# A change to a kernel

A Trainium2 kernel in Tile. Each change is traced through the code before it is run; then its result is given, and at the end why.

## The inputs

From the reference program:

~~~python
D_MODEL = 2048
BATCH = 1
SEQ = 256
DEPTH = 2
HEAD_DIM = 128
ROPE_THETA = 500000.0
ROPE_DIM = HEAD_DIM // 4
N_MEM = 256
X_HEADS = 4
MOBA_HEADS = 8
MOBA_BLOCK = 256
MOBA_TOPK = 3
MOBA_QCHUNK = 32
NSA_HEADS = 8
NSA_GROUPS = 2
NSA_CMP_LEN = 32
NSA_CMP_STRIDE = 16
NSA_SEL_LEN = 64
NSA_TOPK = 16
NSA_WINDOW = 512
NSA_QCHUNK = 64
WIN_QBLOCK = 128
RET_HEADS = 8
RET_DK = 256
RET_DV = 512
RET_CHUNK = 128
RET_THETA = 10000.0
D_FF = 5632
CONV_WIDTH = 3
N_EVEN = (DEPTH + 1) // 2
N_ODD = DEPTH // 2
RMS_EPS = 1e-6
NEG = -1e30
FORCE = 1e9
AB_SIZES = (MOBA_HEADS * HEAD_DIM,) * 3 + (NSA_HEADS * HEAD_DIM,) + (NSA_GROUPS * HEAD_DIM,) * 6 + (NSA_HEADS * 3,)
AB_COLS = sum(AB_SIZES)
C_SIZES = (RET_HEADS * RET_DK,) * 2 + (RET_HEADS * RET_DV,) * 2
C_COLS = sum(C_SIZES)
kernel_name = 'hybrid_moba_nsa_retention_convffn'
~~~

The reference program's inputs, by name, type and shape:

~~~text
x: float32 [1, 256, 2048]
mem: float32 [1, 256, 2048]
positions: int32 [1, 256]
norm_mix: float32 [2, 2048]
norm_cross: float32 [2, 2048]
norm_ffn: float32 [2, 2048]
norm_mem: float32 [2048]
norm_final: float32 [2048]
w_in_ab: float32 [1, 2048, 5656]
cmp_pe_k: float32 [1, 32, 128]
cmp_w1_k: float32 [1, 4096, 128]
cmp_w2_k: float32 [1, 128, 128]
cmp_pe_v: float32 [1, 32, 128]
cmp_w1_v: float32 [1, 4096, 128]
cmp_w2_v: float32 [1, 128, 128]
w_out_ab: float32 [1, 2048, 2048]
w_in_c: float32 [1, 2048, 12288]
ret_gn: float32 [1, 8, 512]
w_out_c: float32 [1, 4096, 2048]
w_q_x: float32 [2, 2048, 512]
w_kv_x: float32 [2, 2048, 1024]
w_o_x: float32 [2, 512, 2048]
w_up: float32 [2, 2048, 11264]
conv_w: float32 [2, 3, 11264]
conv_b: float32 [2, 11264]
w_down: float32 [2, 5632, 2048]
~~~

## The kernel

This version passes the check below.

~~~python
from contextlib import ExitStack
from collections import deque
from itertools import chain
import numpy as np
import concourse.bass as bass
import concourse.tile as tile
from concourse import mybir
from concourse._compat import with_exitstack
from concourse.masks import make_identity
F32 = mybir.dt.float32
F32R = mybir.dt.float32r
BF16 = mybir.dt.bfloat16
I32 = mybir.dt.int32
AF = mybir.ActivationFunctionType
ALU = mybir.AluOpType
AX = mybir.AxisListType
P = 128
S = 256
D = 2048
ND = D // P
EPS = 1e-6
NEG = -1e30
D_FF = 5632
NFF = D_FF // P
RET_HEADS = 8
FFN_CHUNKS = (6, 6, 8, 8, 8, 8)
MAGIC = 12582912.0
PAR, PAR_END = {}, 0
for _name, _n in (("mix", 32), ("cross", 32), ("mem", 16), ("ffn", 32), ("gn", 32), ("pe_k", 32),
                  ("pe_v", 32), ("conv0", 352), ("conv1", 352)):
    PAR[_name] = (PAR_END, PAR_END + _n)
    PAR_END += _n
def cols(c0, c1, n):
    return [(c, n) for c in range(c0, c1, n)]
WIDTHS = {
    "w_in_ab": cols(0, 2048, 256) + cols(2048, 3072, 512) + cols(3072, 5376, 256) + [(5376, 280)],
    "w_in_c": cols(0, 4096, 256) + cols(4096, 12288, 512),
    "w_up": cols(0, 2 * D_FF, 256),
    "w_q_x": cols(0, 512, 256),
    "w_kv_x": cols(0, 512, 256) + [(512, 512)],
    "w_out_ab": cols(0, D, 512),
    "w_out_c": cols(0, D, 512),
    "w_o_x": cols(0, D, 512),
    "w_down": cols(0, D, 512),
}
PI_IN = 3.1415925
def pieces(value, n, bits, top):
    out, rest, q = [], float(value), float(top)
    for _ in range(n):
        p = np.floor(rest / q) * q
        out.append(float(p))
        rest -= p
        q /= 2.0**bits
    out.append(float(np.float32(rest)))
    return out
@with_exitstack
def hybrid_kernel(ctx: ExitStack, tc: tile.TileContext, a, out):
    nc = tc.nc
    pe, act, dve, pool = nc.tensor, nc.scalar, nc.vector, nc.gpsimd
    sb = ctx.enter_context(tc.tile_pool(name="sb", bufs=1))
    ps = ctx.enter_context(tc.tile_pool(name="ps", bufs=1, space=bass.MemoryType.PSUM))
    count = [0]
    def new(shape, dt=F32, tag=None, bufs=1):
        count[0] += 1
        name = f"t{count[0]}"
        return sb.tile(shape, dt, name=name, tag=tag or name, bufs=bufs)
    def work(shape=(P, S), tag="w", bufs=12):
        return new(list(shape), F32, tag, bufs)
    def long():
        return new([P, 512], F32, "long", 9)
    def small(n):
        return new([P, n], F32, "small", 12)
    def acc_tile():
        count[0] += 1
        return ps.tile([P, 2, 512], F32, name=f"acc{count[0]}", tag="acc", bufs=2)
    def bank():
        count[0] += 1
        return ps.tile([P, 512], F32, name=f"bank{count[0]}", tag="bank", bufs=4)
    def slab_tile():
        return new([P, 2 * S], F32R, "xs", 32)
    ident = new([P, P])
    make_identity(nc, ident)
    ones = new([P, P])
    pool.memset(ones, 1.0)
    eps = new([P, 1])
    pool.memset(eps, EPS)
    ident_bf = new([P, P], BF16)
    stack = new([P, 32])
    def raw_tile():
        return new([P, 1024], F32, "raw", 4)
    par = new([P, PAR_END])
    def load_par(eng, *names):
        c0, c1 = PAR[names[0]][0], PAR[names[-1]][1]
        eng.dma_start(par[:, c0:c1], a["par"][:, c0:c1])
    def gain(name):
        return par[:, PAR[name][0] : PAR[name][1]]
    conv = [gain(f"conv{l}").rearrange("p (i j) -> p i j", i=4) for l in range(2)]
    def slabs4(name, i, dst, eng):
        eng.dma_start(dst, a[name][:, i * 4 * S : (i + 1) * 4 * S].rearrange("p (s t) -> p s t", t=S))
    class Norm:
        def __init__(self):
            self.sq = new([P, 8], F32, "sq", 2)
        def add(self, t, g):
            junk = new([P, 512], F32, "p", 7)
            act.activation(junk, part(t, g), AF.Square, accum_out=self.sq[:, 4 * t + g : 4 * t + g + 1])
        def column(self, c=None):
            v = small(2)
            dve.tensor_reduce(v, self.sq.rearrange("p (t i) -> p t i", t=2), axis=AX.X, op=ALU.add)
            self.c = rsqrt_of(v, D, c)
            return self.c
        def row_steps(self):
            self.r = new([P, S], F32, "rstd", 2)
            self.column()
            yield
            yield
            act.activation(self.r, on_rows(self.c), AF.Copy)
    def rsqrt_col(sums, n):
        b = bank()
        for t in range(2):
            pe.matmul(b[:, t : t + 1], sums[:, t * P : (t + 1) * P], ones[:, 0:1], start=True, stop=True)
        return rsqrt_of(b[:, 0:2], n)
    def rsqrt_of(sums, n, r=None):
        v = small(2)
        dve.tensor_scalar(v, sums, 1.0 / n, EPS, op0=ALU.mult, op1=ALU.add)
        i = new([P, 2], I32, "smalli", 4)
        dve.tensor_scalar(i, v.bitcast(I32), 1, None, op0=ALU.logical_shift_right)
        r = r.bitcast(I32) if r is not None else new([P, 2], I32, "rcol", 4)
        dve.tensor_scalar(r, i, -1.0, 1597463007.0, op0=ALU.mult, op1=ALU.add)
        r = r.bitcast(F32)
        dve.tensor_scalar_mul(v, v, -0.5)
        for _ in range(3):
            q = small(2)
            dve.tensor_mul(q, r, r)
            dve.tensor_mul(q, q, v)
            dve.scalar_tensor_tensor(r, q, 1.5, r, op0=ALU.add, op1=ALU.mult)
        return r
    def on_rows(col):
        b = bank()
        for t in range(2):
            pe.matmul(b[:, t * P : (t + 1) * P], col[:, t : t + 1].to_broadcast([P, P]), ident, start=True, stop=True)
        return b[:, 0:S]
    def xhat_hi(x, h, gcol):
        act.activation(x[:, 0:S], h, AF.Copy, scale=gcol)
    def xhat_lo(x, h, gcol):
        dve.scalar_tensor_tensor(x[:, S:], h, gcol, x[:, 0:S].bitcast(F32), op0=ALU.mult, op1=ALU.subtract)
    def xhat(h, gcol):
        x = slab_tile()
        xhat_hi(x, h, gcol)
        xhat_lo(x, h, gcol)
        return x
    def split(src):
        x = slab_tile()
        act.activation(x[:, 0:S], src, AF.Copy)
        dve.tensor_sub(x[:, S:], src, x[:, 0:S].bitcast(F32))
        return x
    class Weight:
        def __init__(self, name, k, layer=0):
            self.flat, self.k = a[name][layer], k
        def part(self, s, m, c0, ncol):
            o = self.k * c0 + s * P * ncol
            return self.flat[o : o + P * m * ncol].rearrange("(p f) -> p f", p=P)
    def weights(w, s0, ns, c0, ncol):
        per = 1024 // ncol
        for r0 in range(0, ns, per):
            m = min(per, ns - r0)
            raw, hi, lo = raw_tile(), new([P, 1024], F32R, "whi", 4), new([P, 1024], F32R, "wlo", 4)
            nc.sync.dma_start(raw[:, 0 : m * ncol], w.part(s0 + r0, m, c0, ncol))
            act.activation(hi[:, 0 : m * ncol], raw[:, 0 : m * ncol], AF.Copy)
            dve.tensor_sub(lo[:, 0 : m * ncol], raw[:, 0 : m * ncol], hi[:, 0 : m * ncol].bitcast(F32))
            for i in range(m):
                yield hi[:, i * ncol : (i + 1) * ncol], lo[:, i * ncol : (i + 1) * ncol]
    def product_b(w, xs, c0, evac, s0=0, n=2):
        run(product_b_steps(weights(w, s0, len(xs), c0, 2 * P), xs, evac), n=n)
    side = deque()
    def pump(n=2):
        for g in [side[i] for i in range(min(n, len(side)))]:
            if next(g, run) is run:
                side.remove(g)
    def run(*gens, n=2):
        gens = list(gens)
        while gens:
            for g in list(gens):
                if next(g, run) is run:
                    gens.remove(g)
                pump(n)
    def product_b_steps(ws, xs, evac, step=4, n=None, turn=True):
        acc = acc_tile()
        n = n or len(xs)
        for i, k0 in enumerate(range(0, n, step)):
            ks = range(k0, min(k0 + step, n))
            parts = [next(ws) for _ in ks]
            last = ks[-1] == n - 1
            kj = [(k, j) for k in ks for j in range(2)]
            jk = [(k, j) for j in range(2) for k in ks]
            def upper(order, end):
                for k, j in order:
                    pe.matmul(acc[:, j, :], parts[k - k0][0][:, j * P : (j + 1) * P], xs[k], start=(k == 0),
                              stop=(end and k == n - 1))
            def lower(order, end):
                for k, j in order:
                    pe.matmul(acc[:, j, 0:S], parts[k - k0][1][:, j * P : (j + 1) * P], xs[k][:, 0:S], start=False,
                              stop=(end and k == n - 1))
            if turn and i % 2:
                lower(kj, False)
                upper(jk if last else kj, last)
            else:
                upper(kj, False)
                lower(jk if last else kj, last)
            if not last:
                yield
        for j in range(2):
            evac(j, acc[:, j, :])
    def product_a(w, xs, c0, ncol, evac, n=2):
        run(product_a_steps(w, xs, c0, ncol, evac), n=n)
    def product_a_steps(w, xs, c0, ncol, evac, s0=0, ws=None, n=None):
        n = n or len(xs)
        ws = ws or weights(w, s0, n, c0, ncol)
        acc = acc_tile()
        for k in range(n):
            hi, lo = next(ws)
            for t in range(2):
                o = acc[:, t, 0:ncol]
                xh = xs[k][:, t * P : (t + 1) * P]
                xl = xs[k][:, S + t * P : S + (t + 1) * P]
                pe.matmul(o, xh, hi, start=(k == 0), stop=False)
                pe.matmul(o, xh, lo, start=False, stop=False)
                pe.matmul(o, xl, hi, start=False, stop=(k == n - 1))
            if k % 2 and k < n - 1:
                yield
        for t in range(2):
            evac(t, acc[:, t, 0:ncol])
    def halves(acc):
        t = work()
        act.activation(t, acc[:, S:], AF.Copy)
        u = work()
        dve.tensor_add(u, acc[:, 0:S], t)
        return u
    def into(dst, acc, row):
        dve.tensor_mul(dst, halves(acc), row)
    res = [new([P, D]) for _ in range(2)]
    def part(t, g):
        return res[t][:, 512 * g : 512 * g + 512]
    def feed(norm, xs, gains):
        def turn(g):
            yield
            yield
            for s in range(4 * g, 4 * g + 4):
                b = bank()
                for t in range(2):
                    pe.transpose(b[:, t * P : (t + 1) * P], res[t][:, s * P : (s + 1) * P], ident)
                xs[s] = xhat(b[:, 0:S], gains[:, s : s + 1])
        def f(g):
            for t in range(2):
                norm.add(t, g)
            side.append(turn(g))
        return f
    w_ab = Weight("w_in_ab", D)
    xs_mix = []
    x_in = [long().rearrange("p (s t) -> p s t", t=S) for _ in range(ND // 2)]
    held = [[], []]
    ready = [deque(), deque()]
    first = [product_b_steps(iter(ready[i].popleft, None), xs_mix, lambda j, acc, i=i: held[i].append(halves(acc)),
                             step=2, n=ND) for i in range(2)]
    cst, cmask, tri_f, posi = new([P, 4]), new([P, 2, 16]), work((P, P)), new([P, S], I32, "w", 12)
    def load_x(p):
        nc.sync.dma_start(x_in[p].rearrange("p s t -> p (s t)"), a["x"][:, 2 * p * S : (2 * p + 2) * S])
    def load_rows(t, g):
        nc.sync.dma_start(part(t, g), a["rows"][t * P : (t + 1) * P, 512 * g : 512 * g + 512])
    engines = {mybir.EngineType.Activation, mybir.EngineType.DVE, mybir.EngineType.PE}
    with tc.manual_schedule(engines=engines):
        act.activation(new([P, 1]), eps, AF.Copy, scale=eps)
        load_par(nc.sync, "mix")
        for p in range(ND // 2):
            i, c = p // 2, slice(p % 2 * 512, p % 2 * 512 + 512)
            if p % 2 == 0:
                raws = [raw_tile() for _ in range(2)]
                his = [new([P, 1024], F32R, "whi", 4) for _ in range(2)]
                los = [new([P, 1024], F32R, "wlo", 4) for _ in range(2)]
            if p < 4:
                load_x(p)
            for q in range(2):
                if p < 4 or p % 2 == 0:
                    d = c if p < 4 else slice(0, 1024)
                    nc.sync.dma_start(raws[q][:, d], w_ab.part(4 * i, 4, 4096 + 256 * q, 256)[:, d])
            if p == 3:
                for x in range(4, 8):
                    load_x(x)
            if p in (4, 6):
                for g in range(2):
                    load_rows(p // 2 - 2, g)
            for s in (2 * p, 2 * p + 1):
                xs_mix.append(slab_tile())
                xhat_hi(xs_mix[s], x_in[p][:, s % 2, :], gain("mix")[:, s : s + 1])
            if p == 0:
                dve.tensor_copy(his[0][:, c], raws[0][:, c])
            for s in (2 * p, 2 * p + 1):
                xhat_lo(xs_mix[s], x_in[p][:, s % 2, :], gain("mix")[:, s : s + 1])
            for q in range(2):
                if p or q:
                    act.activation(his[q][:, c], raws[q][:, c], AF.Copy)
                dve.tensor_sub(los[q][:, c], raws[q][:, c], his[q][:, c].bitcast(F32))
                ready[q].extend((his[q][:, k : k + 256], los[q][:, k : k + 256]) for k in range(c.start, c.stop, 256))
            for g in first:
                next(g, None)
            if p == 3:
                for t in (cst, cmask.rearrange("p t n -> p (t n)"), tri_f, posi.bitcast(F32), gain("cross"), gain("conv0")):
                    dve.memset(t[:, 0:1], 0.0)
    col = new([P, 2])
    row = new([P, S], F32, "rstd", 2)
    kcv = [long().rearrange("p (g n) -> p g n", g=2) for _ in range(2)]
    tri = new([P, P], BF16)
    def setup_steps():
        load_par(pool, "cross", "pe_v")
        pool.dma_start(tri_f, a["c_tri"])
        dve.tensor_copy(tri, tri_f)
        dve.tensor_copy(ident_bf, ident)
        dve.tensor_reduce(stack, ident.rearrange("p (q c) -> p c q", c=32), axis=AX.X, op=ALU.add)
        pool.dma_start(cmask, a["c_cmask"])
        yield
        load_par(pool, "conv0", "conv1")
    sin_l, cos_l = {}, {}
    def angle_steps(l, posi=None):
        posi = new([P, S], I32, "w", 12) if posi is None else posi
        pool.dma_start(posi, a["positions"][0].partition_broadcast(P))
        yield
        yield
        x, y, k = work(), work(), work()
        dve.tensor_copy(k, posi)
        dve.tensor_scalar_mul(x, k, cst[:, 1 - l : 2 - l])
        for period, parts in ((two_pi * 4096, pieces(two_pi * 4096, 6, 7, 256.0)),
                              (two_pi, pieces(two_pi, 4, 7, 2.0**-4))):
            dve.tensor_scalar(k, x, 1.0 / period, MAGIC, op0=ALU.mult, op1=ALU.add)
            dve.tensor_scalar(k, k, MAGIC, None, op0=ALU.subtract)
            for i, c in enumerate(parts):
                dve.scalar_tensor_tensor(x, k, -c, x, op0=ALU.mult, op1=ALU.add)
                if i % 3 == 2:
                    yield
        dve.tensor_scalar(y, x, np.pi / 2, -two_pi, op0=ALU.is_gt, op1=ALU.mult)
        dve.scalar_tensor_tensor(y, x, np.pi / 2, y, op0=ALU.add, op1=ALU.add)
        for src, dst in ((x, sin_l), (y, cos_l)):
            dve.tensor_scalar(src, src, PI_IN, -PI_IN, op0=ALU.min, op1=ALU.max)
            dst[l] = new([P, S]) if l else new([P, S], F32, "k", 12)
            act.activation(dst[l], src, AF.Sin)
    two_pi = 2.0 * np.pi
    pool.dma_start(cst, a["c_cols"])
    def softmax(s, spans, scale=1.0, gate=None):
        p = new([P, 512], F32, "p", 7)
        nm, sm, r = small(2), small(2), small(2)
        for t, (c0, c1) in enumerate(spans):
            dve.tensor_reduce(nm[:, t : t + 1], s[:, c0:c1], axis=AX.X, op=ALU.max, negate=True)
        if scale != 1.0:
            dve.tensor_scalar_mul(nm, nm, scale)
        for t, (c0, c1) in enumerate(spans):
            act.activation(p[:, c0:c1], s[:, c0:c1], AF.Exp, bias=nm[:, t : t + 1], scale=scale,
                           accum_out=sm[:, t : t + 1])
        dve.reciprocal(r, sm)
        if gate is not None:
            dve.tensor_mul(r, r, gate)
        for t, (c0, c1) in enumerate(spans):
            dve.tensor_scalar_mul(p[:, c0:c1], p[:, c0:c1], r[:, t : t + 1])
        return p
    def transposed(p, blocks, width):
        b = bank()
        for i, (t, kb) in enumerate(blocks):
            c = t * width + kb * P
            pe.transpose(b[:, i * P : (i + 1) * P], p[:, c : c + P], ident)
        n = len(blocks) * P
        pt = new([P, 512], F32, "p", 7)
        act.activation(pt[:, 0:n], b[:, 0:n], AF.Copy)
        return pt
    CAUSAL = ((0, P), (P, 3 * P))
    def causal(q, k, gate=None):
        s = bank()
        pe.matmul(s[:, 0:P], q[:, 0:P], k[:, 0:P], start=True, stop=False)
        pe.matmul(s[:, 0:P], ident_bf, tri, start=False, stop=True)
        pe.matmul(s[:, P : 3 * P], q[:, P:], k, start=True, stop=False)
        pe.matmul(s[:, 2 * P : 3 * P], ident_bf, tri, start=False, stop=True)
        return softmax(s, CAUSAL, 1.0, gate)
    def causal_t(p):
        return transposed(p, [(0, 0), (0, 1), (0, 2)], 0)
    def pv(o, v, pt, c0, first=True, last=True):
        pe.matmul(o[:, 0:S], v[0][:, c0 : c0 + P], pt[:, 0:S], start=first, stop=False)
        pe.matmul(o[:, P:S], v[1][:, c0 : c0 + P], pt[:, S : 3 * P], start=False, stop=last)
    mem_rms = []
    def mem_part(i):
        m = raw_tile()
        nc.sync.dma_start(m, a["mem"][:, 4 * i * S : (4 * i + 4) * S])
        return m
    def mem_rms_steps():
        total = new([P, S])
        for i in range(4):
            m = mem_part(i)
            act.activation(m, m, AF.Square)
            dve.tensor_add(m[:, 0:512], m[:, 0:512], m[:, 512:])
            if i == 0:
                dve.tensor_add(total, m[:, 0:S], m[:, S : 2 * S])
            else:
                dve.tensor_add(m[:, 0:S], m[:, 0:S], m[:, S : 2 * S])
                dve.tensor_add(total, total, m[:, 0:S])
            yield
            yield
        c = new([P, 2])
        b = bank()
        for t in range(2):
            pe.matmul(b[:, t : t + 1], total[:, t * P : (t + 1) * P], ones[:, 0:1], start=True, stop=True)
        rsqrt_of(b[:, 0:2], D, c)
        yield
        yield
        act.activation(total, on_rows(c), AF.Copy)
        mem_rms.extend((total, c))
    def cross(l, xs, norm, head_done):
        scale = P**-0.5
        qt, kt = [], []
        def ev_q(j, acc):
            q = new([P, S], F32, "k", 12)
            into(q, acc, norm.r)
            qt.append(q)
        xm = []
        w_q, w_kv, w_o = Weight("w_q_x", D, l), Weight("w_kv_x", D, l), Weight("w_o_x", 512, l)
        def mem_steps():
            for i in range(4):
                m = mem_part(i)
                for s in range(4):
                    xm.append(xhat(m[:, s * S : (s + 1) * S], gain("mem")[:, 4 * i + s : 4 * i + s + 1]))
                yield
        side.extend((norm.row_steps(), mem_steps()))
        run(*[product_b_steps(weights(w_q, 0, ND, 2 * P * blk, 2 * P), xs, ev_q) for blk in range(2)], n=4)
        def ev_k(j, acc):
            k = new([P, S], F32, "k", 12)
            into(k, acc, mem_rms[0])
            kt.append(k)
        os, vs = [None] * 4, []
        def head(h):
            yield
            s = bank()
            for t in range(2):
                pe.matmul(s[:, t * S : (t + 1) * S], qt[h][:, t * P : (t + 1) * P], kt[h], start=True, stop=True)
            p = softmax(s, ((0, S), (S, 2 * S)), scale)
            yield
            yield
            yield
            pt = transposed(p, [(t, kb) for kb in range(2) for t in range(2)], S)
            while not vs:
                yield
            o = bank()
            for kb in range(2):
                pe.matmul(o[:, 0:S], vs[kb][:, h * P : (h + 1) * P], pt[:, kb * S : (kb + 1) * S], start=(kb == 0), stop=(kb == 1))
            os[h] = split(o[:, 0:S])
        for blk in range(2):
            product_b(w_kv, xm, blk * 2 * P, ev_k, n=4)
            side.extend(head(2 * blk + i) for i in range(2))
        v = [long(), long()]
        product_a(w_kv, xm, 512, 512, lambda t, acc: act.activation(v[t], acc, AF.Copy, scale=mem_rms[1][:, t : t + 1]),
                  n=4)
        vs.extend(v)
        while side:
            pump(4)
        out_product(w_o, os, 0, head_done)
    def residual(g, done=None):
        def ev(t, acc):
            dve.tensor_add(part(t, g), part(t, g), acc)
            if t and done is not None:
                done(g)
        return ev
    def out_product(w, xs, s0, done=None):
        for g in range(4):
            run(product_a_steps(w, xs, 512 * g, 512, residual(g, done), s0=s0))
    def mixer_ab(xs, row, col, kcv):
        w = w_ab
        scale = P**-0.5
        cos_k, cos_q, row_q = new([P, S], F32, "tabs", 3), new([P, S], F32, "tabs", 3), new([P, S], F32, "tabs", 3)
        sin_k = new([32, S])
        def start_steps():
            norm = Norm()
            for g in range(4):
                if g > 1:
                    for t in range(2):
                        load_rows(t, g)
            for g in range(4):
                for t in range(2):
                    norm.add(t, g)
                yield
            norm.column(col)
            yield
            act.activation(row, on_rows(col), AF.Copy)
            for i in range(2):
                for j in range(2):
                    dve.tensor_mul(kcv[i][:, j, :], held[i][j], row)
            yield from angle_steps(0, posi)
            dve.tensor_copy(cos_k, row)
            dve.tensor_mul(cos_k[0:32, :], row[0:32, :], cos_l[0][0:32, :])
            dve.tensor_scalar_mul(cos_q, cos_k, scale)
            dve.tensor_scalar_mul(row_q, row, scale)
            dve.scalar_tensor_tensor(sin_k, sin_l[0][0:32, :], cst[0:32, 2:3], row[0:32, :], op0=ALU.mult, op1=ALU.mult)
        swap = [(i + 16) % 32 for i in range(32)]
        def rotated(dst, u, isq):
            m = work()
            dve.stream_shuffle(m[0:32, :], u[0:32, :], swap)
            dve.tensor_mul(dst, u, cos_q if isq else cos_k)
            dve.scalar_tensor_tensor(m[0:32, :], m[0:32, :], scale if isq else 1.0, sin_k, op0=ALU.mult, op1=ALU.mult)
            dve.tensor_add(dst[0:32, :], dst[0:32, :], m[0:32, :])
        def block(c0, ev):
            product_b(w, xs, c0, ev)
        def compress(i, kind, t, done):
            rs = []
            for f in range(8):
                r = new([P, 512], F32, "xs", 32)
                nc.sync.dma_start(r, a["cmp_w1_" + kind][:, 512 * f : 512 * f + 512])
                rs.append(r.rearrange("p (l j) -> p l j", j=P))
                yield
            v = t.rearrange("p g (n l) -> p l g n", l=16)
            es = []
            for f in range(2):
                pe_t = gain("pe_" + kind)[:, 16 * f : 16 * f + 16]
                e = long().rearrange("p (l c) -> p l c", c=32)
                pool.memset(e[:, :, 30:32], 0.0)
                for g in range(2):
                    dve.tensor_add(e[:, :, 15 * g : 15 * g + 15], v[:, :, g, f : f + 15],
                                   pe_t.unsqueeze(2).to_broadcast([P, 16, 15]))
                es.append(e)
            hq = bank()
            w2 = new([P, P], F32, "cmp_w2", 1)
            nc.sync.dma_start(w2, a["cmp_w2_" + kind][0])
            for li in range(8):
                if li % 2 == 0:
                    yield
                for q in range(4):
                    ll = 8 * q + li
                    pe.matmul(hq[32 * q : 32 * q + 32, 0:P], es[ll // 16][:, ll % 16], rs[ll // 4][:, ll % 4, :],
                              start=(li == 0), stop=(li == 7))
            hs4 = work((P, P))
            act.activation(hs4, hq[:, 0:P], AF.Copy)
            yield
            yield
            hp = bank()
            pe.matmul(hp[:, 0:32], hs4, stack, start=True, stop=True)
            yield
            ex = small(32)
            act.activation(ex[:, 0:30], hp[:, 0:30], AF.Exp, scale=-1.0)
            dve.tensor_scalar_add(ex[:, 0:30], ex[:, 0:30], 1.0)
            dve.reciprocal(ex[:, 0:30], ex[:, 0:30])
            if kind == "k":
                hs = small(32)
                dve.tensor_mul(hs[:, 0:30], hp[:, 0:30], ex[:, 0:30])
                yield
                yield
                b = bank()
                pe.matmul(b[:, 0:30], w2, hs[:, 0:30], start=True, stop=True)
                kc = new([P, 2, 15])
                dve.tensor_copy(kc.rearrange("p g n -> p (g n)"), b[:, 0:30])
                done.append(kc)
            else:
                hss = []
                for g in range(2):
                    hs = new([P, 4, 32], F32, "cmp_hs", 2)
                    pool.memset(hs, 0.0)
                    for r in range(4):
                        dve.tensor_mul(hs[:, r, 0:15], hp[:, 15 * g : 15 * g + 15], ex[:, 15 * g : 15 * g + 15])
                    hss.append(hs)
                yield
                yield
                vcs = []
                for g in range(2):
                    b = bank()
                    pe.matmul(b[:, 0:P], hss[g].rearrange("p r n -> p (r n)"), w2, start=True, stop=True)
                    vc = new([P, P])
                    dve.tensor_copy(vc, b[:, 0:P])
                    vcs.append(vc)
                done.append(vcs)
        vs = long().rearrange("p (t c) -> p t c", t=2)
        vw = long().rearrange("p (t c) -> p t c", t=2)
        ks = [long().rearrange("p (g n) -> p g n", g=2) for _ in range(2)]
        gate = new([P, 2, 24])
        def ev_w(t, acc):
            act.activation(vw[:, t, :], acc[:, 0:256], AF.Copy, scale=col[:, t : t + 1])
            dve.tensor_scalar(gate[:, t, :], acc[:, 256:280], col[:, t : t + 1], -1.0, op0=ALU.mult, op1=ALU.mult)
        comp = []
        side.extend((start_steps(), setup_steps()))
        side.append(compress(0, "k", kcv[0], comp))
        product_a(w, xs, 4864, 256, lambda t, acc: act.activation(vs[:, t, :], acc, AF.Copy, scale=col[:, t : t + 1]))
        product_a(w, xs, 5376, 280, ev_w)
        act.activation(gate, gate, AF.Exp)
        dve.tensor_scalar_add(gate, gate, 1.0)
        dve.reciprocal(gate, gate)
        side.append(compress(1, "v", kcv[1], comp))
        block(4608, lambda j, acc: rotated(ks[0][:, j, :], halves(acc), False))
        block(5120, lambda j, acc: rotated(ks[1][:, j, :], halves(acc), False))
        gate_v = gate.rearrange("p t (h c) -> p t h c", c=3)
        def nsa_queries(g, blk, qr, qu):
            def ev(j, acc):
                u = halves(acc)
                q0 = new([P, S], F32, "k", 12)
                dve.tensor_mul(q0, u, row_q)
                q1 = new([P, S], F32, "k", 12)
                rotated(q1, u, True)
                qu.append(q0)
                qr.append(q1)
            block(3072 + (2 * g + blk) * 2 * P, ev)
        def nsa_group(g, qr, qu):
            yield
            yield
            while not comp:
                yield
            sc = bank()
            scv = sc[:, 0:128].rearrange("p (t r n) -> p t r n", t=2, r=4)
            for t in range(2):
                for r in range(4):
                    pe.matmul(scv[:, t, r, 0:15], qu[r][:, t * P : (t + 1) * P], comp[0][:, g, :], start=True, stop=True)
            e = work((P, 2, 4, 16))
            pcp = work((P, 2, 4, 32))
            pool.memset(pcp, 0.0)
            for t in range(2):
                dve.tensor_add(e[:, t, :, 0:15], scv[:, t, :, 0:15],
                               cmask[:, t, 0:15].unsqueeze(1).to_broadcast([P, 4, 15]))
            mx = small(8)
            mxv = mx.rearrange("p (t r) -> p t r", t=2)
            dve.tensor_reduce(mxv, e[:, :, :, 0:15], axis=AX.X, op=ALU.max)
            dve.tensor_scalar_max(mx, mx, -1e29)
            for t in range(2):
                dve.tensor_sub(e[:, t, :, 0:15], e[:, t, :, 0:15],
                               mxv[:, t, :].unsqueeze(2).to_broadcast([P, 4, 15]))
            act.activation(e[:, :, :, 0:15], e[:, :, :, 0:15], AF.Exp)
            sm = small(8)
            smv = sm.rearrange("p (t r) -> p t r", t=2)
            dve.tensor_reduce(smv, e[:, :, :, 0:15], axis=AX.X, op=ALU.add)
            dve.tensor_scalar_max(sm, sm, 1e-30)
            dve.reciprocal(sm, sm)
            dve.tensor_mul(smv, smv, gate_v[:, :, 4 * g : 4 * g + 4, 0])
            for t in range(2):
                dve.tensor_mul(pcp[:, t, :, 0:15], e[:, t, :, 0:15],
                               smv[:, t, :].unsqueeze(2).to_broadcast([P, 4, 15]))
            side.extend(nsa_head(g, r, qr[r]) for r in range(4))
            yield
            yield
            yield
            b = bank()
            for t in range(2):
                pe.transpose(b[:, t * P : (t + 1) * P], pcp[:, t].rearrange("p r n -> p (r n)"), ident)
            pct = work()
            dve.tensor_copy(pct, b[:, 0:S])
            pcts[g] = pct
        def nsa_head(g, r, q):
            h = 4 * g + r
            p_s = causal(q, ks[0][:, g, :], gate_v[:, :, h, 1])
            p_w = causal(q, ks[1][:, g, :], gate_v[:, :, h, 2])
            yield
            yield
            t_s = causal_t(p_s)
            yield
            t_w = causal_t(p_w)
            yield
            while len(comp) < 2:
                yield
            vc = comp[1]
            o = bank()
            pe.matmul(o[:, 0:S], vc[g][32 * r : 32 * r + 32, :], pcts[g][32 * r : 32 * r + 32, :], start=True, stop=False)
            pv(o, (vs[:, 0], vs[:, 1]), t_s, g * P, first=False, last=False)
            pv(o, (vw[:, 0], vw[:, 1]), t_w, g * P, first=False)
            os[8 + h] = split(o[:, 0:S])
        def moba_head(i, q, k, v):
            yield
            yield
            p = causal(q, k)
            yield
            yield
            t = causal_t(p)
            yield
            o = bank()
            pv(o, v, t, (i % 4) * P)
            os[i] = split(o[:, 0:S])
        os, pcts = [None] * 16, {}
        for g in range(2):
            qr, qu = [], []
            for blk in range(2):
                nsa_queries(g, blk, qr, qu)
            side.append(nsa_group(g, qr, qu))
        for quad in range(2):
            v = [long(), long()]
            product_a(w, xs, 2048 + quad * 512, 512,
                      lambda t, acc: act.activation(v[t], acc, AF.Copy, scale=col[:, t : t + 1]))
            for pair in range(2):
                i0 = 4 * quad + 2 * pair
                qs, kk = [], []
                def evq(j, acc):
                    q = new([P, S], F32, "k", 12)
                    rotated(q, halves(acc), True)
                    qs.append(q)
                def evk(j, acc):
                    k = new([P, S], F32, "k", 12)
                    rotated(k, halves(acc), False)
                    kk.append(k)
                block(i0 * P, evq)
                block(1024 + i0 * P, evk)
                side.extend(moba_head(i0 + j, qs[j], kk[j], v) for j in range(2))
        order = list(range(8, 16)) + list(range(0, 8))
        return order, os
    def ffn(l, xs, norm, done):
        side.append(norm.row_steps())
        cp = conv[l]
        w_up, w_down = Weight("w_up", D, l), Weight("w_down", D_FF, l)
        def convolved(acc, j):
            t = work()
            act.activation(t, acc[:, S:], AF.Copy)
            u = long()[:, 0 : S + 2]
            pool.memset(u[:, 0:2], 0.0)
            dve.tensor_add(t, acc[:, 0:S], t)
            dve.tensor_mul(u[:, 2:], t, norm.r)
            c = work()
            act.activation(c, u[:, 2:], AF.Identity, bias=cp[:, 3, j : j + 1], scale=cp[:, 2, j : j + 1])
            dve.scalar_tensor_tensor(c, u[:, 1 : S + 1], cp[:, 1, j : j + 1], c, op0=ALU.mult, op1=ALU.add)
            dve.scalar_tensor_tensor(c, u[:, 0:S], cp[:, 0, j : j + 1], c, op0=ALU.mult, op1=ALU.add)
            return c
        def up(s0, n):
            os = []
            for pair in range(n // 2):
                j0 = s0 + 2 * pair
                gs = []
                def ev_gate(j, acc):
                    c = convolved(acc, j0 + j)
                    sg = new([P, S], F32, "k", 12)
                    act.activation(sg, c, AF.Silu)
                    gs.append(sg)
                def ev_val(j, acc):
                    c = convolved(acc, NFF + j0 + j)
                    dve.tensor_mul(c, c, gs[j])
                    os.append(split(c))
                product_b(w_up, xs, j0 * P, ev_gate, n=4)
                product_b(w_up, xs, (NFF + j0) * P, ev_val)
            return os
        s0, prev = 0, None
        for n in FFN_CHUNKS:
            os = up(s0, n)
            if prev is not None:
                out_product(w_down, prev[1], prev[0])
            prev = (s0, os)
            s0 += n
        out_product(w_down, prev[1], prev[0], done)
    def mixer_c(xs, norm, done):
        w = Weight("w_in_c", D)
        w_out = Weight("w_out_c", 2 * D)
        cos_r, sin_r = new([P, S], F32, "tabs", 3), new([P, S], F32, "tabs", 3)
        def start_steps():
            yield from norm.row_steps()
            dve.tensor_mul(cos_r, cos_l[1], norm.r)
            dve.tensor_mul(sin_r, sin_l[1], norm.r)
        side.append(start_steps())
        def rot_block(c0):
            us = []
            product_b(w, xs, c0, lambda j, acc: us.append(halves(acc)))
            r = long().rearrange("p (d n) -> p d n", d=2)
            m = work()
            dve.tensor_mul(r[:, 0, :], us[0], cos_r)
            dve.tensor_mul(m, us[1], sin_r)
            dve.tensor_sub(r[:, 0, :], r[:, 0, :], m)
            m = work()
            dve.tensor_mul(r[:, 1, :], us[0], sin_r)
            dve.tensor_mul(m, us[1], cos_r)
            dve.tensor_add(r[:, 1, :], r[:, 1, :], m)
            return r
        def head(h, os):
            dec = new([P, S], F32, "k", 12)
            pool.dma_start(dec, a["c_decay"][h])
            q = rot_block(h * 2 * P)
            k = rot_block(D + h * 2 * P)
            v = [long(), long()]
            def ev_v(t, acc):
                sm = small(1)
                act.activation(v[t], acc, AF.Identity, scale=norm.c[:, t : t + 1], accum_out=sm)
                dve.tensor_scalar_mul(sm, sm, -1.0 / 512)
                dve.tensor_scalar_add(v[t], v[t], sm)
            product_a(w, xs, 2 * D + h * 512, 512, ev_v)
            y = [long(), long()]
            ready = []
            def attend():
                sp = bank()
                for d in range(2):
                    pe.matmul(sp[:, 0:S], k[:, d, 0:P], q[:, d, :], start=(d == 0), stop=(d == 1))
                for d in range(2):
                    pe.matmul(sp[:, S : S + P], k[:, d, P:], q[:, d, P:], start=(d == 0), stop=(d == 1))
                pr = new([P, 512], F32, "p", 7)
                dve.tensor_mul(pr[:, 0:S], sp[:, 0:S], dec)
                dve.tensor_mul(pr[:, S : S + P], sp[:, S : S + P], dec[:, 0:P])
                yield
                yield
                ssq = small(2)
                for t in range(2):
                    b = bank()
                    pe.matmul(b, pr[:, t * P : (t + 1) * P], v[0], start=True, stop=(t == 0))
                    if t:
                        pe.matmul(b, pr[:, S : S + P], v[1], start=False, stop=True)
                    act.activation(y[t], b, AF.Copy)
                    act.activation(new([P, 512], F32, "p", 7), y[t], AF.Square, accum_out=ssq[:, t : t + 1])
                ready.append(rsqrt_of(ssq, 512))
            side.append(attend())
            sg = [new([P, 512], F32, "p", 7) for _ in range(2)]
            product_a(w, xs, 2 * D + 4096 + h * 512, 512,
                      lambda t, acc: act.activation(sg[t], acc, AF.Silu, scale=norm.c[:, t : t + 1]))
            def gated():
                while not ready:
                    yield
                for t in range(2):
                    dve.scalar_tensor_tensor(y[t], y[t], ready[0][:, t : t + 1], sg[t], op0=ALU.mult, op1=ALU.mult)
                yield
                yield
                for s in range(4):
                    b = bank()
                    for t in range(2):
                        pe.transpose(b[:, t * P : (t + 1) * P], y[t][:, s * P : (s + 1) * P], ident)
                    os[4 * (h % 2) + s] = xhat(b[:, 0:S], gain("gn")[:, 4 * h + s : 4 * h + s + 1])
                    if s == 1:
                        yield
            side.append(gated())
        prev = None
        for hp in range(RET_HEADS // 2):
            os = [None] * 8
            head(2 * hp, os)
            head(2 * hp + 1, os)
            if prev is not None:
                out_product(w_out, prev[1], prev[0])
            prev = (8 * hp, os)
        out_product(w_out, prev[1], prev[0], done)
    class Ordered:
        def __init__(self, order, os):
            self.order, self.os = order, os
        def __getitem__(self, k):
            return self.os[self.order[k]]
    def stage(gains):
        norm, xs = Norm(), [None] * ND
        return norm, xs, feed(norm, xs, gains)
    def mix_out(g, os, done):
        w = Weight("w_out_ab", D)
        ws = chain(weights(w, 8, 8, g * 512, 512), weights(w, 0, 8, g * 512, 512))
        return product_a_steps(None, os, 0, 512, residual(g, done), ws=ws, n=ND)
    def layers():
        os = Ordered(*mixer_ab(xs_mix, row, col, kcv))
        norm, xs, done = stage(gain("cross"))
        run(mix_out(0, os, done), mix_out(1, os, done))
        assert not any(x is None for x in os.os)
        side.extend((angle_steps(1), mem_rms_steps()))
        for g in range(2, 4):
            run(mix_out(g, os, done), n=4)
        n_ffn, xs_f, done = stage(gain("ffn"))
        cross(0, xs, norm, done)
        n_mix, xs_m, done = stage(gain("mix")[:, ND:])
        ffn(0, xs_f, n_ffn, done)
        norm, xs, done = stage(gain("cross")[:, ND:])
        mixer_c(xs_m, n_mix, done)
        n_ffn, xs_f, done = stage(gain("ffn")[:, ND:])
        cross(1, xs, norm, done)
        norm = Norm()
        gains = [long() for _ in range(4)]
        for g in range(4):
            pool.dma_start(gains[g], a["norm_final"][g * 512 : (g + 1) * 512].partition_broadcast(P))
        ys = {}
        def final(g):
            for t in range(2):
                norm.add(t, g)
                ys[t, g] = new([P, 512], F32, "xs", 32)
                dve.tensor_mul(ys[t, g], part(t, g), gains[g])
        ffn(1, xs_f, n_ffn, final)
        c = norm.column()
        for g in range(4):
            for t in range(2):
                y = ys[t, g]
                if t == 0:
                    dve.tensor_scalar_mul(y, y, c[:, t : t + 1])
                else:
                    act.activation(y, y, AF.Copy, scale=c[:, t : t + 1])
                (nc.sync if t == 0 else act).dma_start(out[0, t * P : (t + 1) * P, g * 512 : (g + 1) * 512], y)
    with tc.manual_schedule(engines={mybir.EngineType.PE}):
        layers()
def constants():
    q, k = np.arange(P)[:, None], np.arange(P)[None, :]
    tri = np.where(k <= q, 0.0, NEG).astype(np.float32)
    tok = np.arange(2)[None, :, None] * P + np.arange(P)[:, None, None]
    cmask = np.where(np.arange(16)[None, None, :] * 16 + 31 <= tok, 0.0, NEG).astype(np.float32)
    def inv(theta, half):
        e = -np.arange(half, dtype=np.float32) / np.float32(half)
        return np.power(np.float64(np.float32(theta)), e.astype(np.float64)).astype(np.float32)
    cols = np.zeros((P, 4), np.float32)
    cols[:, 0] = inv(10000.0, 128)
    cols[:, 1] = inv(500000.0, 16)[np.arange(P) % 16]
    cols[:, 2] = np.where(np.arange(P) % 32 < 16, -1.0, 1.0)
    g = 1.0 - 2.0 ** (-5.0 - np.arange(RET_HEADS))
    n, m = np.arange(2 * P)[None, None, :], np.arange(P)[None, :, None]
    decay = np.where(n >= m, g[:, None, None] ** np.maximum(n - m, 0), 0.0) / 16.0
    return {"c_tri": tri, "c_cmask": cmask, "c_cols": cols, "c_decay": decay.astype(np.float32)}
def columns(v):
    return np.ascontiguousarray(v.reshape(-1, P).T)
def features(v):
    return np.ascontiguousarray(v[0].T.reshape(ND, P, S).transpose(1, 0, 2).reshape(P, ND * S))
def laid_out(name, w):
    groups = FFN_CHUNKS if name == "w_down" else (w.shape[1] // P,)
    out = []
    for c0, n in WIDTHS[name]:
        s0 = 0
        for g in groups:
            for r0 in range(0, g, 1024 // n):
                m = min(1024 // n, g - r0)
                r = (s0 + r0) * P
                part = w[:, r : r + m * P, c0 : c0 + n].reshape(-1, m, P, n).transpose(0, 2, 1, 3)
                out.append(part.reshape(-1, m * P * n))
            s0 += g
    return np.concatenate(out, axis=1)
def arranged(inputs):
    data = {k: np.ascontiguousarray(inputs[k]) for k in ("positions", "cmp_w2_k", "cmp_w2_v")}
    for k in ("cmp_w1_k", "cmp_w1_v"):
        data[k] = np.ascontiguousarray(inputs[k].reshape(-1, P, P).transpose(1, 0, 2).reshape(P, -1))
    data["x"], data["mem"] = features(inputs["x"]), features(inputs["mem"])
    data["rows"], data["norm_final"] = np.ascontiguousarray(inputs["x"][0]), np.ascontiguousarray(inputs["norm_final"])
    par = {"mix": inputs["norm_mix"], "cross": inputs["norm_cross"], "mem": inputs["norm_mem"], "ffn": inputs["norm_ffn"],
           "gn": inputs["ret_gn"], "pe_k": inputs["cmp_pe_k"], "pe_v": inputs["cmp_pe_v"]}
    for l in range(2):
        par[f"conv{l}"] = np.concatenate([inputs["conv_w"][l], inputs["conv_b"][l][None]])
    data["par"] = np.concatenate([columns(par[k]) for k in PAR], axis=1)
    for name in WIDTHS:
        data[name] = laid_out(name, inputs[name])
    return data
def kernel(**inputs):
    import concourse.bacc as _bacc
    from concourse.bass_utils import run_bass_kernel_spmd as _run
    nc = _bacc.Bacc("TRN2", target_bir_lowering=False, num_devices=1)
    arrays, args = {}, {}
    data = arranged({k: np.asarray(v) for k, v in inputs.items()})
    data.update(constants())
    for name, v in data.items():
        arrays[f"in_{name}_dram"] = v
        args[name] = nc.dram_tensor(f"in_{name}_dram", v.shape, mybir.dt.from_np(v.dtype), kind="ExternalInput").ap()
    out = nc.dram_tensor("out_0_dram", (1, S, D), F32, kind="ExternalOutput").ap()
    with tile.TileContext(nc) as tc:
        hybrid_kernel(tc, args, out)
    r = _run(nc, [arrays], core_ids=[0])
    return r.results[0]["out_0_dram"]
~~~

## The check

Each version is built for the chip and then run in the instruction-level simulator with its race detector on. The run must end, and the outputs must be finite and agree with the reference within bounds. A version can fail by a data race, a semaphore race, a deadlock, NaN or inf, wrong values, a read of memory that it has not written, or a refusal by the build. The simulator fills memory that was never written with NaN and refuses most reads of bytes that still belong to an earlier tile. Tile gives a tile its slot at its first write; tiles of one tag take their slots in the order in which the code first writes them, while other ready work may be reordered; a deadlock over slots is found when the kernel is built.

## Change 1, to the kernel above

~~~diff
--- before.py
+++ after.py
@@ -71,8 +71,8 @@
     def small(n):
         return new([P, n], F32, "small", 12)
     def acc_tile():
-        count[0] += 1
-        return ps.tile([P, 2, 512], F32, name=f"acc{count[0]}", tag="acc", bufs=2)
+        count[0] += 2
+        return [ps.tile([P, 512], F32, name=f"acc{count[0] + i}", tag="acc", bufs=4) for i in range(2)]
     def bank():
         count[0] += 1
         return ps.tile([P, 512], F32, name=f"bank{count[0]}", tag="bank", bufs=4)
@@ -194,11 +194,11 @@
             jk = [(k, j) for j in range(2) for k in ks]
             def upper(order, end):
                 for k, j in order:
-                    pe.matmul(acc[:, j, :], parts[k - k0][0][:, j * P : (j + 1) * P], xs[k], start=(k == 0),
+                    pe.matmul(acc[j], parts[k - k0][0][:, j * P : (j + 1) * P], xs[k], start=(k == 0),
                               stop=(end and k == n - 1))
             def lower(order, end):
                 for k, j in order:
-                    pe.matmul(acc[:, j, 0:S], parts[k - k0][1][:, j * P : (j + 1) * P], xs[k][:, 0:S], start=False,
+                    pe.matmul(acc[j][:, 0:S], parts[k - k0][1][:, j * P : (j + 1) * P], xs[k][:, 0:S], start=False,
                               stop=(end and k == n - 1))
             if turn and i % 2:
                 lower(kj, False)
@@ -209,7 +209,7 @@
             if not last:
                 yield
         for j in range(2):
-            evac(j, acc[:, j, :])
+            evac(j, acc[j])
     def product_a(w, xs, c0, ncol, evac, n=2):
         run(product_a_steps(w, xs, c0, ncol, evac), n=n)
     def product_a_steps(w, xs, c0, ncol, evac, s0=0, ws=None, n=None):
@@ -219,7 +219,7 @@
         for k in range(n):
             hi, lo = next(ws)
             for t in range(2):
-                o = acc[:, t, 0:ncol]
+                o = acc[t][:, 0:ncol]
                 xh = xs[k][:, t * P : (t + 1) * P]
                 xl = xs[k][:, S + t * P : S + (t + 1) * P]
                 pe.matmul(o, xh, hi, start=(k == 0), stop=False)
@@ -228,7 +228,7 @@
             if k % 2 and k < n - 1:
                 yield
         for t in range(2):
-            evac(t, acc[:, t, 0:ncol])
+            evac(t, acc[t][:, 0:ncol])
     def halves(acc):
         t = work()
         act.activation(t, acc[:, S:], AF.Copy)
@@ -285,9 +285,6 @@
             if p == 3:
                 for x in range(4, 8):
                     load_x(x)
-            if p in (4, 6):
-                for g in range(2):
-                    load_rows(p // 2 - 2, g)
             for s in (2 * p, 2 * p + 1):
                 xs_mix.append(slab_tile())
                 xhat_hi(xs_mix[s], x_in[p][:, s % 2, :], gain("mix")[:, s : s + 1])
@@ -472,17 +469,19 @@
         sin_k = new([32, S])
         def start_steps():
             norm = Norm()
-            for g in range(4):
-                if g > 1:
-                    for t in range(2):
-                        load_rows(t, g)
-            for g in range(4):
-                for t in range(2):
-                    norm.add(t, g)
-                yield
+            tg = [(t, g) for g in range(4) for t in range(2)]
+            for i in range(10):
+                if i < 8:
+                    load_rows(*tg[i])
+                if i > 1:
+                    norm.add(*tg[i - 2])
+                if i < 9:
+                    yield
             norm.column(col)
             yield
             act.activation(row, on_rows(col), AF.Copy)
+            for t in range(2):
+                dve.tensor_scalar_mul(vs[:, t, :], vs[:, t, :], col[:, t : t + 1])
             for i in range(2):
                 for j in range(2):
                     dve.tensor_mul(kcv[i][:, j, :], held[i][j], row)
@@ -502,6 +501,8 @@
         def block(c0, ev):
             product_b(w, xs, c0, ev)
         def compress(i, kind, t, done):
+            for _ in range(8):
+                yield
             rs = []
             for f in range(8):
                 r = new([P, 512], F32, "xs", 32)
@@ -577,7 +578,7 @@
         comp = []
         side.extend((start_steps(), setup_steps()))
         side.append(compress(0, "k", kcv[0], comp))
-        product_a(w, xs, 4864, 256, lambda t, acc: act.activation(vs[:, t, :], acc, AF.Copy, scale=col[:, t : t + 1]))
+        product_a(w, xs, 4864, 256, lambda t, acc: act.activation(vs[:, t, :], acc, AF.Copy))
         product_a(w, xs, 5376, 280, ev_w)
         act.activation(gate, gate, AF.Exp)
         dve.tensor_scalar_add(gate, gate, 1.0)
~~~

### Trace

1. The diff, in order.
 - `acc_tile` returns a list of two `[P, 512]` PSUM tiles, tag "acc" with bufs=4, instead of one `[P, 2, 512]` tile with bufs=2.
 - `product_b_steps` and `product_a_steps` index `acc[j]` or `acc[t]` in the matmuls and the evac calls.
 - The prelude loses its `load_rows` calls at p = 4 and 6.
 - `start_steps` loads all eight row pieces, one per pump, squares each two pumps later, and scales `vs` in place by `col`.
 - `compress` yields eight times before its first DMA.
 - The 4864 product evacuates `vs` unscaled.

2. PSUM space and names. A `[P, 512]` F32 tile is 2048 bytes, one bank. Four "acc" plus four "bank" slots make eight banks, the whole PSUM, as 2*2 + 4 did. With count at c after the increment, the names are acc c and acc c+1; the next call is at c+2 or later, so no two coincide. Tiles named t or bank have other prefixes.

3. Is the indexing legal? `acc[j]` goes whole to `pe.matmul`, as `b` does in `attend`. Evacs slice `acc[:, S:]` and `acc[:, 0:S]`, in range for 512 columns. In product_a `acc[t][:, 0:ncol]` has 280, 256 or 512 columns. Every matmul stays in one bank, and k == 0 carries `start` over the columns its group uses. The lower matmuls have start=False and come after the upper one of k = 0, since i = 0 takes the else branch. The Trainium skill's PSUM page says `first_mm` clears one bank's bits, so separate tiles do not disturb each other.

4. Could finer slots deadlock? First writes follow code order: j = 0 then j = 1, or t = 0 then t = 1. Two interleaved products, as in `first` or the two `mix_out`, hold exactly four slots. A following product's first matmul formerly waited for both banks of a pair; now it waits for one at a time. The waits are a subset of the old ones. Can ACT or DVE read a bank while PE writes it? `evac(0)` reads `acc[0]` after its stop, while PE may still write `acc[1]`, another bank. ACT and DVE both read one bank in `ev_w`, but within one tile, where the bank dependencies order them.

5. Is `vs` written before it is scaled? `product_a_steps` with n = 16 yields at k = 1, 3, ..., 13, so it takes 8 nexts with one `pump(2)` after each. The `vs` evac is in next 8, ahead of pump 8. `start_steps` sits first in `side`: i = 0..8 yield on pumps 1..9; pump 10 does i = 9, `norm.column(col)` and yields; pump 11 runs `on_rows(col)` and the scaling. Pump 11 falls in the second product_a (pumps 9 to 16). So the evac write precedes the scaling, and `col` precedes it by one pump. Readers of `vs` are the NSA heads, after pump 39.

6. Scaling operands: `[P, 256]` F32 in SBUF, in place over an identical pattern, with a `[P, 1]` fp32 pointer scalar, the form `softmax` uses on `p`. Partition is token within t, as the old `scale=col[:, t : t + 1]` had it. The product is applied once.

7. Rows. Loads i = 0..7 cover all (t, g). `norm.add(*tg[i - 2])` for i = 2..9 covers the same eight, each after its load, filling all eight columns of `sq`. `res` has no earlier reader once the prelude loads go, and the residual adds come much later.

8. Other users of `col`, `row` and the tables. `ev_w` runs in next 16, ahead of pump 16; `col` dates from pump 10. `kcv` is written at pump 11. `angle_steps` has 2 + 2 + 1 = 5 yields, on pumps 11 to 15, so `cos_k`, `row_q` and `sin_k` are written at pump 16. Their first reader, the 4608 block, evacuates between pumps 19 and 20. That closes with three pumps to spare.

9. `compress` k enters the first two at pump 3, after `setup_steps` leaves at pump 2. It idles on pumps 3..10, issues DMAs on 11..18, and reads `kcv[0]` on 19, after 11. Its `comp` append is next 26, pump 28. `compress` v idles on 17..24, loads on 25..32, reads on 33 and appends on 42. The order k, v in `comp` holds. The single `cmp_w2` slot: v's DMA at pump 33 follows k's last matmul at 28.

10. Can the delay leave `os` entries None for `mix_out`? Group 0 is appended after pump 32, passes `while not comp` at 35 and sets `pcts[0]` at 38. Head 0 takes pumps 39..43, its `comp[1]` test met since v ended on 42. Heads 1 to 3 end on 47, 48 and 52. Group 1 ends on 54; heads 4 to 7 end on 57, 59, 62 and 64. The MoBA heads 0 to 3 then need 22 more nexts, about 11 pumps, finishing near 75. Heads 4 and 5 arrive after 80 and end by 86; 6 and 7 arrive after 88. The backlog is gone before the last MoBA heads, so the tail is unaltered.

11. Slots moved by the delay.
 - Tag "long" (9): live are `vs`, `kcv` 2, `vw`, k's `es` 2 and `ks` 2, which is 8. At pump 33 k's `es` and `kcv[0]` are free, so 5 + 2.
 - Tag "k" (12): the last group 1 queries need four slots before pump 40, freed by group 0's score matmuls at 35. The MoBA queries before 52 and keys before 56 use heads 0 to 3, whose score matmuls are at 39, 43, 44 and 48. Later ones use group 1's `qu`, freed at 51.
 - Tag "xs" (32): 16 slabs plus 8 plus 8 `rs`; `split` begins at 43, after k's eight are done (23) and v's (37).
 - Tag "w" (12): `held` 4, `tri_f` and `posi` stay until pump 11 or so; nothing else takes more than a few.
 - Tag "bank" (4): v's `hq`, pumps 34 to 37, leaves three slots for `sc`, whose release needs no later PE work.
 None needs a release from a later PE instruction.

12. Weighing. Nothing found writes late, reads early or exceeds a space. The riskiest new access is the in-place scaling of `vs` at pump 11, closed by the 4864 evac `act.activation(vs[:, t, :], acc, AF.Copy)` emitted before pump 8. Next is the table margin of step 8. The forecast is that the version will pass.

Verdict before the run: it passes the check (chance of passing: 90 in 100).

### Result

The version passed the check. It also gave the right result on a Trainium2 chip.

## Why change 1 passed

A near version read memory that it had not written, or went out of bounds:

~~~text
RuntimeError: Attempt to read data for sbuf tensor t74_371 (id: 75) accessed memory that's uninitialized
~~~

From that version to this one:

~~~diff
--- before.py
+++ after.py
@@ -481,4 +481,6 @@
             yield
             act.activation(row, on_rows(col), AF.Copy)
+            for t in range(2):
+                dve.tensor_scalar_mul(vs[:, t, :], vs[:, t, :], col[:, t : t + 1])
             for i in range(2):
                 for j in range(2):
@@ -577,5 +579,5 @@
         side.extend((start_steps(), setup_steps()))
         side.append(compress(0, "k", kcv[0], comp))
-        product_a(w, xs, 4864, 256, lambda t, acc: act.activation(vs[:, t, :], acc, AF.Copy, scale=col[:, t : t + 1]))
+        product_a(w, xs, 4864, 256, lambda t, acc: act.activation(vs[:, t, :], acc, AF.Copy))
         product_a(w, xs, 5376, 280, ev_w)
         act.activation(gate, gate, AF.Exp)
~~~

The place most likely to break was the order between `norm.column(col)` and the 4864 evacuation. Each `product_a` of `mixer_ab` makes 8 `next` calls with one `pump(2)` after each, so that evacuation is written in the 8th, ahead of pump 8. The staggered loads let `start_steps` reach `norm.column(col)` only on pump 10.

The near version kept `scale=col[:, t : t + 1]` in the 4864 evacuation, so it read `col` before any written instruction had filled it. A dependency can only tie a read to a write already traced, so nothing made the read wait. The message reports an SBUF tensor read uninitialized; it prints `t74_371`, and counting the increments of `count` in `new` and `acc_tile` up to `col = new([P, 2])` gives `col` the name `t74`, which fits the only lines that differ.

Here the evacuation is a plain `AF.Copy`, and `dve.tensor_scalar_mul(vs[:, t, :], vs[:, t, :], col[:, t : t + 1])` stands on pump 11, after `col` and after `vs` is written, and well before the NSA heads read `vs`. `ev_w` still takes `col` directly, safely: it runs in the 16th `next`. The deciding rule, that the code must write a tile before it reads it, comes from the code's order and the message.

The trace in hindsight. Step 5 decided it: evacuation before pump 8, `col` on pump 10, scaling on pump 11; step 8 closed `ev_w` and the tables. The pump counts of steps 5 and 8 to 10 recount correctly.

Step 11 has one slip: "`tri_f` and `posi` stay until pump 11 or so". `tri_f` is last read on pump 1 in `setup_steps`; `posi` is read by `dve.tensor_copy(k, posi)` on pump 13, since `angle_steps` yields on 11 and 12. The tag "w" has room either way.

The pass settles the slot doubts of steps 4 and 11 for this build; the right result on the chip is a separate run.

To carry over. When a change delays a generator that fills a statistic, count its pumps against the `next` call in which each reader is written. A product evacuated before that pump must be left unscaled and scaled afterwards.
